# A change to a kernel

A Trainium2 kernel in raw Bass. Each change is traced through the code before it is run; then its result is given, and at the end why.

## The inputs

From the reference program:

~~~python
D_MODEL = 2048
BATCH = 1
SEQ = 256
DEPTH = 1
D_MIX = D_MODEL
D_POOL = D_MIX // 4
D_HYENA = 3 * D_MIX // 8
D_GMLP = D_MIX - D_POOL - D_HYENA
POOL_WINDOWS = (2, 4, 8, 16)
N_POOL_GROUPS = len(POOL_WINDOWS)
POOL_GROUP_DIM = D_POOL // N_POOL_GROUPS
HYENA_GROUP_DIM = 128
N_HYENA_GROUPS = D_HYENA // HYENA_GROUP_DIM
FILTER_BANDS = 16
FILTER_EMB = 1 + 2 * FILTER_BANDS
FILTER_HIDDEN = 64
DECAY_TARGET = 1e-2
FAST_DECAY_PCT = 0.3
SLOW_DECAY_PCT = 1.5
CHUNK = 128
GMLP_HEAD_DIM = 128
N_GMLP_HEADS = D_GMLP // GMLP_HEAD_DIM
D_IN_PROJ = D_POOL + 3 * D_HYENA + 2 * D_GMLP
D_FF = 5632
CONV_WIDTH = 3
RMS_EPS = 1e-6
LN_EPS = 1e-5
N_MIXERS = 4
Q_BLOCK = 128
EPS = 1e-6
FOX_HEADS = 16
FOX_HEAD_DIM = D_MODEL // FOX_HEADS
LRU_WIDTH = 2688
LRU_BLOCKS = 16
LRU_BLOCK_DIM = LRU_WIDTH // LRU_BLOCKS
CONV_WIDTH_2 = 4
LRU_C = 8.0
SB_HEADS = 16
SB_HEAD_DIM = D_MODEL // SB_HEADS
MLSTM_HEADS = 4
MLSTM_QK_DIM = D_MODEL // 2 // MLSTM_HEADS
MLSTM_CHUNK = 64
def setup_inputs(seed=0):
    out = dict(first_inputs(seed))
    for name, value in second_inputs(seed + 1).items():
        if name != "x":
            out[name + "_2"] = value
    return out
def setup_inputs(seed=0):
    import zlib
    import numpy as np
    out = dict(_drawn_inputs(seed))
    spreads = {}
    factors = {'pool_b': 2.668,
     'hy_short_b': 5.814,
     'hy_filt_freq1': 8.0,
     'hy_filt_freq2': 8.0,
     'gm_ln_b': 6.35,
     'ffn_conv_b': 3.434}
    for name, (base, spread) in spreads.items():
        noise = np.random.default_rng([zlib.crc32(name.encode()), seed]).standard_normal(out[name].shape)
        drawn = base * np.exp(spread * noise) if base else spread * noise
        out[name] = __import__('jax').numpy.asarray(drawn.astype(out[name].dtype))
    for name, factor in factors.items():
        out[name] = (out[name] * factor).astype(out[name].dtype)
    return out
~~~

## The kernel

This version passes the check below. Parts that the changes do not touch are left out, as marked.

~~~python
import math
from contextlib import ExitStack
import numpy as np
import concourse.bass as bass
from concourse import mybir
F = mybir.dt.float32
R = mybir.dt.float32r
ALU = mybir.AluOpType
ACT = mybir.ActivationFunctionType
AX = mybir.AxisListType
P = 128
T = 256
# ... lines 13 to 16 left out
HY = 768
NH = 16
# ... lines 19 to 23 left out
LN_EPS = 1e-5
NEG = -1e30
MAGIC = 12582912.0
TWO_PI = (6.28125, 0.0019350051879882812, 3.0199160296e-07)
VW = (D + NH) // 8
# ... lines 29 to 35 stand in the diff
IN_GROUPS = []
for _j in range(3):
    IN_GROUPS += [("x1", _j, 512 + HY + 256 * _j), ("v", _j, 512 + 2 * HY + 256 * _j)]
IN_GROUPS += [("gv", _j, 512 + 3 * HY + HY + 256 * _j) for _j in range(3)]
IN_GROUPS += [("x0", _j, 512 + 256 * _j) for _j in range(3)]
IN_GROUPS += [("pool", _j, 256 * _j) for _j in range(2)]
IN_GROUPS += [("gu", _j, 512 + 3 * HY + 256 * _j) for _j in range(3)]
# ... lines 43 to 86 left out
    FOX_PAIR[_kind, _j] = (4, 5) if (_kind, _j) == ("v", 7) else (0, 1) if (len(FOX_PAIR) - (len(FOX_PAIR) > 2)) % 2 == 0 else (2, 3)
V_ORDER = {7: 0, 0: 1, 1: 2, 2: 3, 3: 4, 4: 5, 5: 6, 6: 7}
ROWS = ((U_OUT, KD, (0, 1, 3, 2)), (U_DOWN, FF // P, (1, 0, 2, 3)), (U_FO, KD, (3, 0, 1, 2)), (U_W2, FF2 // P, (1, 0, 2, 3)))
ROW0 = (0, 16, 60, 76)
BANKS = ((4, 5), (6, 7), (0, 1), (2, 3))
# ... lines 92 to 98 stand in the diff
        def sem(name):
            return ctx.enter_context(nc.semaphore(name))
        raw = [sb(f"raw{i}", [P, UN]) for i in range(RAW)]
        whi = [sb(f"whi{i}", [P, UN], R) for i in range(RING)]
        wlo = [sb(f"wlo{i}", [P, UN], R) for i in range(RING)]
        hh = sb("hh", [P, KD, 2 * T], R)
        hhi, hlo = hh[:, :, 0:T], hh[:, :, T:2 * T]
        X = sb("X", [P, KD, T])
        M = sb("M", [P, 18560])
        cols = sb("cols", [P, NCOL])
        ident = sb("ident", [P, P])
        st = sb("st", [P, 80])
        onesr = sb("ones", [P, P], R)
        ones = onesr[:, :].bitcast(F)
# ... lines 113 to 119 stand in the diff
            if len(shape) == 2:
                v = v.rearrange("p (a b) -> p a b", a=shape[0])
            return v
        def col(name, i, p=P):
            return cols[0:p, COLS[name] + i:COLS[name] + i + 1]
        def piece(q):
            return X[:, 2 * q:2 * q + 2, :].rearrange("p c t -> p (c t)")
        actT = view(0, 4096, 16, T)
        CS = view(4096, 1024)
        Cm = CS[:, 0:512].rearrange("p (m t) -> p m t", m=2)
        Sm = CS[:, 512:1024].rearrange("p (m t) -> p m t", m=2)
        kA = view(5120, 1536, 2, HY)
        kB = view(6656, 1536, 2, HY)
        z = view(8192, 1536, 6, T)
        w3 = M[0:64, 9728:11264]
        decay = view(11264, 768, 2, 384)
        hs = view(12032, 768, 2, 384)
        hd = view(12800, 768, 2, 384)
        zT = view(9728, 1536, 2, HY)
        Pq = view(11264, 1536, 2, HY)
        Qq = view(12800, 1536, 2, HY)
        cx = view(14336, 1024, 4, T)
        tmp = view(15360, 1536, 4, 384)
        pp = view(16896, 1152, 4, 288)
        wpool = view(18048, 512, 4, P)
        fa, fn, fh, fe = (M[0:64, 16896 + 256 * i:17152 + 256 * i] for i in range(4))
        f1 = M[0:64, 17920:18048]
        Xf = X[:, :, :].rearrange("p c t -> p (c t)")
        Xt = Xf.rearrange("p (h f) -> p h f", h=2)
        V = Xf[:, 0:1536].rearrange("p (h c) -> p h c", h=2)
# ... lines 150 to 156 stand in the diff
        fv = view(13312, 512, 2, T)
        gfr = view(16384, D)
# ... lines 159 to 171 stand in the diff
        ytok, g1r = view(4096, 4096, 2, D), view(8192, D)
        mact = view(0, 64 * T, 64, T)
        ytail, g3r = view(0, 4096, 2, D), view(16384, D)
        rstd, rtot = st[:, 10:12], st[:, 30:32]
        mu, sq2, rln = st[:, 12:14], st[:, 14:16], st[:, 32:34]
# ... lines 177 to 180 left out
        acc, sqs = view(14336, 512), [view(512 * q, 512) for q in range(8)]
        SS = [st[:, a:a + 8] for a in (0, 48, 56)] * 2
        DROP = [(view(14848, 512), view(15360, 512))] * 3 + [(view(10496, 512), view(11008, 512)), (view(15360, 512), view(15872, 512)),
                                                             (view(4096, 512), view(4608, 512))]
        r_up, r_a, r_aq, r_b, r_y, r_2, r_4, r_t = (st[:, 64 + 2 * n:66 + 2 * n] for n in range(8))
        s_raw = [sem(f"s_raw{i}") for i in range(RAW)]
        s_hi, s_lo, s_unit = sem("s_hi"), sem("s_lo"), sem("s_unit")
# ... lines 188 to 195 stand in the diff
        s_gainf, s_gain1, s_gain3, s_xt, s_xg, s_yg = (sem(n) for n in ("s_gainf", "s_gain1", "s_gain3", "s_xt", "s_xg", "s_yg"))
        s_fmm, s_sine, s_fa, s_sin, s_f3, s_f3d, s_f4, s_f4e, s_zt, s_zte, s_dft, s_dftd, s_pq, s_idft, s_idftd = (
# ... lines 198 to 208 stand in the diff
        for w, groups in ((A["w_in"], IN_GROUPS), (A["w_out"], OUT_ORDER), (A["ffn_w_up"], UP_GROUPS), (A["ffn_w_down"], range(FF // P)),
                          (A["fox_w_in"], FOX_GROUPS), (A["fox_w_out"], range(KD)), (A["mlp_w1"], W1_GROUPS), (A["mlp_w2"], range(FF2 // P))):
            if isinstance(groups[0], int):
                units += [(w[g * P:(g + 1) * P, :], 1, D) for g in groups]
                continue
            for i in range(2 * len(groups)):
                g, half = (i % 2, i // 2) if i < 4 else (i // 2, i % 2)
                n = VW if groups[g][0] == "v" and w is A["fox_w_in"] else 256
# ... lines 217 to 221 left out
        def row_input(stage, c):
            if stage == 0:
                return (s_pd, c + 1) if c < 4 else (s_idftd, 2 * (c - 4) + 2) if c < 10 else (s_mixd, c - 9)
            return ((s_fact, c + 1), (s_pvt, VALUES_ORDER.index(c) + 1 if c < 16 else 0), (s_m2, c + 1))[stage - 1]
        def hycols(blk):
            return [col("hyw", w * 18 + blk) for w in range(3)], col("hyb", blk)
# ... lines 228 to 239 left out
        def sync(e):
# ... lines 241 to 248 left out
            e.dma_start(X[:, 0:4, :], A["x"][:, 0:4, :]).then_inc(s_x[0], 16)
            load(0)
            e.dma_start(X[:, 4:8, :], A["x"][:, 4:8, :]).then_inc(s_x[1], 16)
            load(1)
            e.dma_start(X[:, 8:12, :], A["x"][:, 8:12, :]).then_inc(s_x[2], 16)
            e.dma_start(X[:, 12:16, :], A["x"][:, 12:16, :]).then_inc(s_x[3], 16)
            for i in range(2, NU):
                load(i)
            for q in range(0, 8, 2):
                j, h = QS[q]
                e.wait_ge(s_fd, q + 1)
                e.dma_start(out[:, h, 512 * j:512 * j + 512], Xt[:, h, 512 * j:512 * j + 512]).then_inc(s_outd, 16)
            e.wait_ge(s_outd, 4 * 16)
            e.wait_ge(s_outp, 4 * 16)
        def gpsimd(e):
            e.memset(ones, 1.0).then_inc(s_ones, 1)
            e.wait_ge(s_raw[1], 16)
            e.dma_start(ident[:, :], A["ident"]).then_inc(s_id, 16)
            for dst, src in ((fe[0:33, :], A["feat"]), (f1, A["filt"]), (w3, A["w3"]), (CS, A["cs"]), (wpool, A["pool_w"])):
                e.dma_start(dst, src).then_inc(s_const, 16)
            e.dma_start(decay, A["decay"][:, :, 0:384]).then_inc(s_decay, 16)
            e.wait_ge(s_sq, 8)
            e.wait_ge(s_lx, 16)
            for dst, src in ((lng, A["gm_ln_g"].partition_broadcast(P)), (lnb, A["gm_ln_b"].partition_broadcast(P)), (wsT, A["gm_w_sT"])):
                e.dma_start(dst, src).then_inc(s_ln, 16)
            e.dma_start(f1s[:, :], A["fscale"]).then_inc(s_fscale, 16)
            e.dma_start(edge[:, :], A["edge"]).then_inc(s_edge, 16)
            e.wait_ge(s_f3d, 9)
            e.dma_start(decay, A["decay"][:, :, 384:768]).then_inc(s_decay, 16)
            for i in range(4):
                m, n = i // 2, i % 2
                s = slice(n * 384, n * 384 + 384)
                e.wait_ge(s_dftd, 4 * i + 2)
                e.tensor_tensor(Pq[:, m, s], Pq[:, m, s], tmp[:, 2 * n, :], ALU.subtract).then_inc(s_pq, 1)
                e.wait_ge(s_dftd, 4 * i + 4)
                e.tensor_tensor(Qq[:, m, s], Qq[:, m, s], tmp[:, 2 * n + 1, :], ALU.add).then_inc(s_pq, 1)
            e.wait_ge(s_f4e, 8)
# ... lines 286 to 292 stand in the diff
            e.wait_ge(s_unit, U_UP)
            e.dma_start(gfr, A["gf_row"].partition_broadcast(P)).then_inc(s_gainf, 16)
            e.wait_ge(s_xg, 8)
# ... lines 296 to 307 stand in the diff
            e.dma_start(g3r, A["g3_row"].partition_broadcast(P)).then_inc(s_gain3, 16)
        def scalar(e):
            done = [0]
            def split(upto):
# ... lines 312 to 319 left out
            def sqrt_table():
                e.activation(st[:, 40:41], ones[:, 0:1], ACT.Sqrt)
            def high(q, gname):
                for c in (2 * q, 2 * q + 1):
                    e.activation(hhi[:, c, :], X[:, c, :], ACT.Copy, scale=col(gname, c)).then_inc(s_hx, 1)
# ... lines 325 to 331 left out
            def turned(stage, j, gname):
                e.wait_ge(s_xt, 4 * stage + j + 1)
                for i in range(4):
                    c = 4 * j + i
                    e.activation(hhi[:, c, :], bank[4 + 2 * (j % 2) + i // 2][:, i % 2 * T:i % 2 * T + T], ACT.Copy,
                                 scale=col(gname, c)).then_inc(s_hx, 1)
# ... lines 338 to 368 left out
            def values(h):
                b = 4 + h % 2 if h < 8 else 4 + h % 4
                e.wait_ge(s_pv, VALUES_ORDER.index(h) + 1)
                e.activation(actT[:, h, :], bank[b][:, 0:T], ACT.Copy).then_inc(s_pvt, 1)
            def side(i):
                for what, n in SIDE.get(i, ()):
# ... lines 375 to 395 left out
                    elif what == "norm_square":
                        e.wait_ge(s_mean, 4)
                        e.wait_ge(s_pq, 8)
                        for m in range(2):
                            e.activation(tmp[:, 0:2, :].rearrange("p a b -> p (a b)"), V[:, m, :], ACT.Square,
                                         accum_out=sq2[:, m:m + 1]).then_inc(s_nsq, 1)
                            e.wait_ge(s_nsq, m + 1)
                    elif what == "norm_root":
                        root(2, rln)
                    elif what == "pool":
                        e.wait_ge(s_unit, U_IN + 2 * (12 + n // 2) + 2)
                        e.wait_ge(s_pad, 4)
                        if n:
                            e.wait_ge(s_pg, (0, 6, 13, 21)[n])
# ... lines 410 to 422 left out
                    elif what == "first_out":
# ... lines 424 to 427 left out
                        e.activation(x, x, ACT.Copy, scale=r_a[:, h:h + 1]).then_inc(s_xout, 1)
                    elif what == "scores":
                        s = Sx[:, n % 4, :]
                        mx, sm = st[:, 22 + 2 * (n % 2):24 + 2 * (n % 2)], st[:, 26 + 2 * (n % 2):28 + 2 * (n % 2)]
                        e.wait_ge(s_scd, 4 * n + 4)
                        e.activation(s[:, 0:P], s[:, 0:P], ACT.Exp, bias=mx[:, 0:1], accum_out=sm[:, 0:1]).then_inc(s_ex, 1)
                        e.activation(s[:, P:384], s[:, P:384], ACT.Exp, bias=mx[:, 1:2], accum_out=sm[:, 1:2]).then_inc(s_ex, 1)
                    elif what == "turn":
                        e.wait_ge(s_tp, n + 1)
                        if 2 <= n < 8:
                            e.wait_ge(s_pv, n - 1)
                        e.activation(PT[:, n % 2 if n < 8 else n - 6, :], bank[6 + n % 2][:, 0:384], ACT.Copy).then_inc(s_pt, 1)
# ... lines 440 to 453 left out
            def rows(stage):
                u0, n, _ = ROWS[stage]
                for k in range(n - 1):
                    split(u0 + k + 2)
                    input_high(stage, k + 3)
# ... lines 459 to 470 left out
            e.dma_start(cols[:, :], A["cols"]).then_inc(s_col, 16)
            e.wait_ge(s_ones, 1)
# ... lines 473 to 486 left out
            for g, (kind, j, _) in enumerate(IN_GROUPS):
# ... lines 488 to 491 left out
                elif kind == "gv":
# ... lines 493 to 495 left out
                    for n in range(2):
                        e.activation(V[:, n, 256 * j:256 * j + 256], bank[b + n][:, 0:T], ACT.Gelu_apprx_tanh, scale=rstd[:, n:n + 1],
                                     accum_out=st[:, 16 + 3 * n + j:17 + 3 * n + j]).then_inc(s_gv, 1)
                elif kind == "gu":
                    e.wait_ge(s_unit, i + 2)
                    for n in range(2):
                        small_terms(b + n, actT[:, 10 + 2 * j + n, :]).then_inc(s_gus, 1)
                    for n in range(2):
                        u = actT[:, 10 + 2 * j + n, :]
                        e.wait_ge(s_ginr, 2 * j + n + 1)
                        e.activation(u, u, ACT.Gelu_apprx_tanh).then_inc(s_gelu, 1)
# ... lines 507 to 516 left out
            e.wait_ge(s_gf, 1)
            rows(1)
            joined(1, "g0")
            for g, (kind, j, _) in enumerate(FOX_GROUPS):
                i, pr = U_FOX + 2 * g, FOX_PAIR[kind, j]
                group(i, ahead=(kind, j) != ("v", 6))
                if kind == "v":
# ... lines 524 to 526 left out
                    for n, b in enumerate(pr):
                        e.activation(vt[:, n, VW * j:VW * j + w], bank[b][:, 0:w], ACT.Copy, scale=rtot[:, n:n + 1]).then_inc(s_v, 1)
                if kind != "v" and (kind, j) != ("q", 0):
                    for kd in ("q", "k") if (kind, j) == ("k", 0) else (kind,):
                        e.wait_ge(s_unit, group_done(U_FOX, 0 if kd != kind else g))
                        for n, b in enumerate(FOX_PAIR[kd, j]):
                            if j >= 2:
                                e.wait_ge(s_sc, 2 * j + n - 3)
                            small_terms(b, qk[:, 4 * (j % 2) + n + (2 if kd == "k" else 0), :]).then_inc(s_qks, 1)
                if kind == "v":
                    if j == 7:
                        e.wait_ge(s_gt, 3)
                        e.activation(lex, lna, ACT.Exp).then_inc(s_ga, 1)
                        e.wait_ge(s_gt, 4)
                        e.activation(lln, lu, ACT.Ln).then_inc(s_ga, 1)
# ... lines 542 to 566 left out
            for q in range(1, 8, 2):
                j, h = QS[q]
                e.wait_ge(s_fd, q + 1)
                e.dma_start(out[:, h, 512 * j:512 * j + 512], Xt[:, h, 512 * j:512 * j + 512]).then_inc(s_outp, 16)
        def vector(e):
            done = [0]
            def split(upto):
                while done[0] <= min(upto, NU - 1):
# ... lines 575 to 577 left out
                    e.tensor_tensor(wlo[i % RING][:, 0:n], raw[i % RAW][:, 0:n], whi[i % RING][:, 0:n].bitcast(F), ALU.subtract).then_inc(s_lo, 1)
                    done[0] += 1
            lows = [0]
            def low(q, gname):
                for c in (2 * q, 2 * q + 1):
                    lows[0] += 1
                    e.wait_ge(s_hx, lows[0])
                    e.scalar_tensor_tensor(hlo[:, c, :], X[:, c, :], col(gname, c), hhi[:, c, :].bitcast(F), ALU.mult, ALU.subtract).then_inc(s_lx, 1)
            def turned(j, gname):
                for i in range(4):
# ... lines 588 to 590 left out
                    e.scalar_tensor_tensor(hlo[:, c, :], bank[4 + 2 * (j % 2) + i // 2][:, i % 2 * T:i % 2 * T + T], col(gname, c),
                                           hhi[:, c, :].bitcast(F), ALU.mult, ALU.subtract).then_inc(s_lx, 1)
            def add_square(n):
# ... lines 594 to 596 left out
                e.tensor_tensor(acc, sqs[0] if n == 1 else acc, sqs[n], ALU.add).then_inc(s_sumd, 1)
            reds = [0]
            def reduced(stage, dst):
                reds[0] += 1
                e.wait_ge(s_ss, 8 * stage + 8)
                e.tensor_reduce(dst, SS[stage].rearrange("p (h j) -> p h j", h=2), AX.X, ALU.add).then_inc(s_red, 1)
# ... lines 603 to 611 left out
            def root(n, sums, scale, eps, dst):
                e.tensor_scalar(dst, sums, scale, eps, ALU.mult, ALU.add).then_inc(s_var, 1)
# ... lines 614 to 619 left out
            def input_low(stage, k):
# ... lines 621 to 627 left out
                e.tensor_tensor(hlo[:, row_slot(stage, k), :], src[:, c, :], hhi[:, row_slot(stage, k), :].bitcast(F), ALU.subtract).then_inc(s_alo, 1)
            def conv(kind, j, pair, done):
# ... lines 630 to 634 left out
                for n in range(2):
                    e.wait_ge(s_cvs, 2 * cg + n + 1)
                    e.tensor_tensor(tiles[n][3], bank[pair + n][:, 0:T], tiles[n][3], ALU.add).then_inc(s_cv0, 1)
# ... lines 638 to 640 left out
                for n, (ws, bias, dst, src) in enumerate(tiles):
                    e.wait_ge(s_cv1, 2 * cg + n + 1)
                    e.scalar_tensor_tensor(dst[:, 1:T], src[:, 0:T - 1], ws[0], dst[:, 1:T], ALU.mult, ALU.add).then_inc(s_cv2, 1)
                for n, (ws, bias, dst, src) in enumerate(tiles):
                    e.wait_ge(s_cv2, 4 * cg + n + 1)
                    e.scalar_tensor_tensor(dst[:, 0:T - 1], src[:, 1:T], ws[2], dst[:, 0:T - 1], ALU.mult, ALU.add).then_inc(s_cv2, 1)
            sines = [0]
            def sine(b, b_col, f_col):
# ... lines 649 to 651 left out
                e.tensor_scalar(fa, bank[b][0:64, 0:T], b_col, f_col, ALU.add, ALU.mult).then_inc(s_sine, 1)
                e.wait_ge(s_sine, at + 1)
                e.tensor_scalar(fn, fa, 1.0 / (2 * math.pi), MAGIC, ALU.mult, ALU.add).then_inc(s_sine, 1)
                e.wait_ge(s_sine, at + 2)
                e.tensor_scalar(fn, fn, -MAGIC, None, ALU.add).then_inc(s_sine, 1)
                for n, c in enumerate(TWO_PI):
                    e.wait_ge(s_sine, at + 3 + n)
                    e.scalar_tensor_tensor(fa, fn, -c, fa, ALU.mult, ALU.add).then_inc(s_sine, 1)
                e.wait_ge(s_sine, at + 6)
                e.tensor_scalar(fa, fa, 3.1415925, -3.1415925, ALU.min, ALU.max).then_inc(s_fa, 1)
            def filter3(n):
                for m in range(2):
# ... lines 664 to 674 left out
                    e.tensor_tensor(tmp[:, m, :], hs[:, m, :], hd[:, m, :], ALU.subtract).then_inc(s_f3d, 1)
                    e.tensor_tensor(tmp[:, 2 + m, :], hs[:, m, :], hd[:, m, :], ALU.add).then_inc(s_f3d, 1)
# ... lines 677 to 686 left out
            def idft(j):
                e.wait_ge(s_idft, j + 1)
                e.wait_ge(s_cv2, 4 * CONV["x0", j // 2] + 4)
                e.scalar_tensor_tensor(z[:, j, :], z[:, j, :], col("skip", j), bank[4 + j % 4][:, 0:T], ALU.mult, ALU.add).then_inc(s_idftd, 1)
                e.wait_ge(s_idftd, 2 * j + 1)
# ... lines 692 to 699 stand in the diff
                a0, cur, nxt, dd = pp[:, 0, :], pp[:, 0, :], pp[:, 1, :], cx[:, g, :]
                e.wait_ge(s_unit, U_IN + 2 * (12 + g // 2) + 2)
                e.wait_ge(s_pad, 4)
                e.wait_ge(s_edge, 16)
                if g:
                    e.wait_ge(s_pg, at)
                e.wait_ge(s_pgs, g + 1)
                e.tensor_tensor(a0[:, c:c + T], bank[g][:, 0:T], a0[:, c:c + T], ALU.add).then_inc(s_pg, 1)
                e.wait_ge(s_pg, at + 1)
                e.tensor_tensor(a0[:, c:c + T], a0[:, c:c + T], rb[:, :], ALU.mult).then_inc(s_pg, 1)
                at += 2
                for n in range(g + 1):
# ... lines 712 to 714 left out
                    e.wait_ge(s_pg, at)
                    e.tensor_tensor(nxt[:, e0:e1], cur[:, e0 + left:e1 + left], cur[:, e0 + right:e1 + right], ALU.add).then_inc(s_pg, 1)
                    at += 1
                    cur, nxt = nxt, pp[:, 2 - n % 2, :]
                e.wait_ge(s_pg, at)
                e.tensor_tensor(cur[:, c:c + 8], cur[:, c:c + 8], edge[:, 16 * g:16 * g + 8], ALU.mult).then_inc(s_pg, 1)
                e.tensor_tensor(cur[:, c + T - 8:c + T], cur[:, c + T - 8:c + T], edge[:, 16 * g + 8:16 * g + 16], ALU.mult).then_inc(s_pg, 1)
                e.wait_ge(s_pg, at + 2)
                e.scalar_tensor_tensor(dd, cur[:, c:c + T], 1.0 / (2 << g), a0[:, c:c + T], ALU.mult, ALU.subtract).then_inc(s_pg, 1)
# ... lines 724 to 738 left out
            def gates(pr):
                e.wait_ge(s_rr, 3)
                e.wait_ge(s_fox, 48)
                for n, b in enumerate(pr):
                    e.wait_ge(s_v, n + 1)
                    e.scalar_tensor_tensor(lfx3[:, n, :], bank[b][:, VW - NH:VW], rtot[:, n:n + 1], fb2[:, n, :], ALU.mult, ALU.add).then_inc(s_gt, 1)
                e.wait_ge(s_gt, 2)
                e.scalar_tensor_tensor(lna, lfx, -1.0, lfx, ALU.mult, ALU.min).then_inc(s_gt, 1)
                e.wait_ge(s_ga, 1)
                e.tensor_scalar(lu, lex, 1.0, None, ALU.add).then_inc(s_gt, 1)
                e.wait_ge(s_gt, 4)
                e.tensor_scalar(lum, lu, -1.0, None, ALU.add).then_inc(s_gt, 1)
                e.tensor_scalar(leq, lu, 1.0, None, ALU.is_equal).then_inc(s_gt, 1)
                e.wait_ge(s_gt, 6)
                e.tensor_tensor(lum, lum, leq, ALU.add).then_inc(s_gt, 1)
                e.wait_ge(s_gt, 7)
                e.reciprocal(lum, lum).then_inc(s_gt, 1)
                e.wait_ge(s_ga, 2)
                e.tensor_tensor(lln, lln, leq, ALU.add).then_inc(s_gt, 1)
                e.wait_ge(s_gt, 9)
                e.tensor_tensor(lln, lln, lex, ALU.mult).then_inc(s_gt, 1)
                e.wait_ge(s_gt, 10)
                e.tensor_tensor(lln, lln, lum, ALU.mult).then_inc(s_gt, 1)
                e.wait_ge(s_gt, 11)
                e.scalar_tensor_tensor(lln, lfx, 0.0, lln, ALU.min, ALU.subtract).then_inc(s_gt, 1)
# ... lines 764 to 775 stand in the diff
            def scores(h):
# ... lines 777 to 789 stand in the diff
            def divide(h):
                s = Sx[:, h % 4, :]
                sm = st[:, 26 + 2 * (h % 2):28 + 2 * (h % 2)]
                e.wait_ge(s_ex, 2 * h + 2)
                e.reciprocal(sm, sm).then_inc(s_dv, 1)
                e.wait_ge(s_dv, 3 * h + 1)
                e.tensor_scalar(s[:, 0:P], s[:, 0:P], sm[:, 0:1], None, ALU.mult).then_inc(s_dv, 1)
                e.tensor_scalar(s[:, P:384], s[:, P:384], sm[:, 1:2], None, ALU.mult).then_inc(s_dv, 1)
            def side(i):
                for what, n in SIDE.get(i, ()):
# ... lines 800 to 825 left out
                    elif what == "norm_mean":
                        e.wait_ge(s_gv, 6)
                        e.tensor_reduce(mu, st[:, 16:22].rearrange("p (h q) -> p h q", h=2), AX.X, ALU.add).then_inc(s_mean, 1)
                        e.wait_ge(s_mean, 1)
                        e.tensor_scalar(mu, mu, -1.0 / HY, None, ALU.mult).then_inc(s_mean, 1)
                        e.wait_ge(s_mean, 2)
                        for m in range(2):
                            e.tensor_scalar(V[:, m, :], V[:, m, :], mu[:, m:m + 1], None, ALU.add).then_inc(s_mean, 1)
                    elif what == "norm_root":
                        e.wait_ge(s_nsq, 2)
                        root(2, sq2, 1.0 / HY, LN_EPS, rln)
                    elif what == "norm_apply":
                        e.wait_ge(s_rcp, 2)
                        e.wait_ge(s_ln, 48)
                        for m in range(2):
                            e.scalar_tensor_tensor(V[:, m, :], V[:, m, :], rln[:, m:m + 1], lng, ALU.mult, ALU.mult).then_inc(s_napp, 1)
                            e.wait_ge(s_napp, 2 * m + 1)
                            e.tensor_tensor(V[:, m, :], V[:, m, :], lnb, ALU.add).then_inc(s_napp, 1)
# ... lines 844 to 847 left out
                    elif what == "pool_mix":
                        e.wait_ge(s_pm, n + 1)
                        e.wait_ge(s_cv2, 36)
                        e.tensor_scalar(actT[:, n, :], bank[4 + n][:, 0:T], col("poolb", n), col("pools", n), ALU.add, ALU.mult).then_inc(s_pd, 1)
# ... lines 852 to 880 left out
            def rows(stage):
                u0, n, _ = ROWS[stage]
                for k in range(n - 1):
                    split(u0 + k + 2)
                    input_low(stage, k + 3)
            def joined(stage, gname):
                def added(q):
# ... lines 888 to 890 left out
                    e.tensor_tensor(x, bank[BANKS[j][h]][:, :], x, ALU.add).then_inc(s_xsum, 1)
# ... lines 892 to 914 left out
            for g, (kind, j, _) in enumerate(IN_GROUPS):
# ... lines 916 to 925 left out
                elif kind == "gu":
                    e.wait_ge(s_unit, i + 2)
                    us = [actT[:, 10 + 2 * j + n, :] for n in range(2)]
                    for n in range(2):
                        e.wait_ge(s_gus, 2 * j + n + 1)
                        e.tensor_tensor(us[n], bank[b + n][:, 0:T], us[n], ALU.add).then_inc(s_gu, 1)
                    for n in range(2):
                        e.wait_ge(s_gu, 2 * j + n + 1)
# ... lines 934 to 951 left out
            e.tensor_tensor(g0c, g0c, gfc, ALU.mult).then_inc(s_gf, 1)
            e.wait_ge(s_gf, 1)
            rows(1)
            joined(1, "g0")
            def out_of_psum(kind, j, done):
# ... lines 957 to 959 left out
                for n, b in enumerate(FOX_PAIR[kind, j]):
                    e.wait_ge(s_qks, at + n + 1)
                    e.tensor_tensor(tiles[n], bank[b][:, 0:T], tiles[n], ALU.add).then_inc(s_qk0, 1)
                for n in range(2):
                    e.wait_ge(s_qk0, at + n + 1)
                    e.scalar_tensor_tensor(tiles[n], tiles[n], P ** -0.5 if kind == "q" else 1.0, rb[:, :], ALU.mult, ALU.mult).then_inc(s_qk, 1)
# ... lines 966 to 981 left out
            def behind_attention(q):
# ... lines 983 to 985 left out
                e.scalar_tensor_tensor(x, ytok[:, h, 512 * j:512 * j + 512], r_y[:, h:h + 1], x, ALU.mult, ALU.add).then_inc(s_xres, 1)
            e.wait_ge(s_gain1, 16)
            e.wait_ge(s_xout, 8)
# ... lines 989 to 1004 left out
            for g in range(len(W1_GROUPS)):
                group(U_W1 + 2 * g, ahead=g != len(W1_GROUPS) - 1)
                for k in (2 * g, 2 * g + 1):
                    e.wait_ge(s_ms, k + 1)
                    e.tensor_tensor(mact[:, k, :], bank[2 * (g % 3) + k % 2][:, 0:T], mact[:, k, :], ALU.add).then_inc(s_relu, 1)
# ... lines 1010 to 1024 left out
            for q, (j, h) in enumerate(QS):
                x = Xt[:, h, 512 * j:512 * j + 512]
                e.wait_ge(s_yg, 8 + q + 1)
                e.scalar_tensor_tensor(x, ytail[:, h, 512 * j:512 * j + 512], r_t[:, h:h + 1], x, ALU.mult, ALU.add).then_inc(s_fd, 1)
        def tensor(e):
# ... lines 1030 to 1039 left out
            def spread(n):
                e.wait_ge(s_dg, 2 * n)
                e.matmul(bank[7][:, 0:T], ones, dg[:, :, :].rearrange("p h t -> p (h t)"), start=True, stop=True).then_inc(s_bc, 1)
# ... lines 1043 to 1045 left out
            def values(h):
# ... lines 1047 to 1049 left out
                e.wait_ge(s_pt, h + 1)
                e.wait_ge(s_v, 10 if h < 8 else 12 if h < 10 else 14 if h in (10, 11, 15) else 16)
                if h >= 12:
                    e.wait_ge(s_pvt, VALUES_ORDER.index(h - 4) + 1)
                e.matmul(bank[b][:, 0:P], vt[:, 0, c], p[:, 0:P], start=True, stop=True)
                e.matmul(bank[b][:, P:T], vt[:, 0, c], p[:, P:T], start=True, stop=False)
# ... lines 1056 to 1088 stand in the diff
                        e.wait_ge(s_ones, 1)
                        e.wait_ge(s_sumd, 7)
                        e.matmul(bank[7][:, 0:T], ones, acc[:, 0:T], start=True, stop=False)
                        e.matmul(bank[7][:, 0:T], ones, acc[:, T:2 * T], start=False, stop=True).then_inc(s_tot, 1)
                    elif what == "up_r_out":
# ... lines 1094 to 1150 left out
                    elif what == "pool_mix":
                        e.wait_ge(s_pg, (6, 13, 21, 30)[n])
                        e.wait_ge(s_idftd, 2 * (4, 5, 2, 3)[n] + 1)
                        e.matmul(bank[4 + n][:, 0:T], wpool[:, n, :], cx[:, n, :], start=True, stop=True).then_inc(s_pm, 1)
                    elif what == "mix":
                        mix(n)
                    elif what == "sums":
                        e.wait_ge(s_gt, 12)
                        for h in range(2):
                            e.matmul(bank[5][0:16, 0:T], ln3[:, h, :], tri[:, h, :], start=(h == 0), stop=(h == 1)).then_inc(s_cum, 1)
                        for o in range(2):
                            for h in range(2):
                                e.matmul(bank[4][:, 32 * o:32 * o + NH], tri[:, h, o * P:o * P + P], ln3[:, h, :],
                                         start=(h == 0), stop=(h == 1)).then_inc(s_cum, 1)
                    elif what == "scores":
                        scores(n)
                    elif what == "turn":
                        e.wait_ge(s_dv, 3 * n + 3)
                        if n >= 2:
                            e.wait_ge(s_pt, n - 1)
                        for i in range(3):
                            t = e.transpose(bank[6 + n % 2][:, i * P:i * P + P], Sx[:, n % 4, i * P:i * P + P], ident[:, :])
                        t.then_inc(s_tp, 1)
# ... lines 1174 to 1207 left out
            def rows(stage, free):
                u0, n, order = ROWS[stage]
                for k in range(n):
                    u, s = u0 + k, row_slot(stage, k)
                    wh, wl = whi[u % RING], wlo[u % RING]
                    e.wait_ge(s_hi, u + 1)
                    e.wait_ge(s_alo, ROW0[stage] + k + 1)
                    if k < n - 1:
                        for j in order if k == 0 else range(4):
                            for h, b in enumerate(BANKS[j]):
                                if k == 0 and free[b]:
                                    e.wait_ge(*free[b])
                                e.matmul(bank[b][:, :], hhi[:, s, h * P:h * P + P], wh[:, 512 * j:512 * j + 512], start=k == 0, stop=False)
                                e.matmul(bank[b][:, :], hlo[:, s, h * P:h * P + P], wh[:, 512 * j:512 * j + 512], start=False, stop=False)
                        e.wait_ge(s_lo, u + 1)
                        for j in range(4):
                            for h, b in enumerate(BANKS[j]):
                                t = e.matmul(bank[b][:, :], hhi[:, s, h * P:h * P + P], wl[:, 512 * j:512 * j + 512], start=False, stop=False)
                        t.then_inc(s_unit, 1)
                        continue
                    e.wait_ge(s_lo, u + 1)
                    for j in range(4):
                        c = slice(512 * j, 512 * j + 512)
                        for h, b in enumerate(BANKS[j]):
                            o, tok = bank[b][:, :], slice(h * P, h * P + P)
                            e.matmul(o, hhi[:, s, tok], wh[:, c], start=False, stop=False)
                            e.matmul(o, hlo[:, s, tok], wh[:, c], start=False, stop=False)
                            e.matmul(o, hhi[:, s, tok], wl[:, c], start=False, stop=True).then_inc(s_unit if (j, h) == (3, 1) else s_row, 1)
                        if stage < 2 and j >= 2:
                            turn(stage, j - 2)
            def in_free(g, n):
                if g < 2:
                    return None
                kind, j, _ = IN_GROUPS[g - 2]
                if kind in ("x1", "v", "x0"):
                    return s_cv0, 2 * CONV[kind, j] + n + 1
                if kind == "gv":
                    return s_gv, 2 * j + n + 1
                if kind == "gu":
                    return s_gu, 2 * j + n + 1
                return s_pg, (0, 6, 13, 21)[2 * j + n] + 1
            for u, g, half in groups(U_IN, len(IN_GROUPS)):
                b = 2 * (g % 2)
# ... lines 1251 to 1257 stand in the diff
                return ((s_xsum, 5 + n), (s_xsum, 7 + n), (s_lx, 28))[g]
            for u, g, half in groups(U_UP, len(UP_GROUPS)):
                b = 2 * (g % 3)
                unit(u, half, (b, b + 1), [up_free(g, n) for n in range(2)], "w", 16 if g == 0 else None)
                if u == U_UP:
# ... lines 1263 to 1265 left out
            rows(1, [up_free(n_up + 1, 0), up_free(n_up + 1, 1), up_free(n_up + 2, 0), up_free(n_up + 2, 1), up_free(n_up, 0), up_free(n_up, 1),
                     None, (s_rb, 1)])
            def fox_free(g, n):
# ... lines 1269 to 1273 left out
                return (s_v, 2 * V_ORDER[j] + n + 1) if kind == "v" else (s_qk0, 4 * j + (2 if kind == "k" else 0) + n + 1)
# ... lines 1275 to 1305 left out
def shape_constants():
# ... lines 1307 to 1315 left out
    def rows(m):
        return m.reshape(2, P, -1).transpose(1, 0, 2)
# ... lines 1318 to 1321 left out
    for g, win in enumerate((2, 4, 8, 16)):
# ... lines 1323 to 1325 left out
        edge[g] = np.concatenate([ratio[:8], ratio[-8:]])
    p = np.arange(P)
    mask = np.zeros((P, T), np.float32)
    mask[:, P:][p[None, :] > p[:, None]] = NEG
    return {
        "feat": np.ascontiguousarray(feat.T),
        "decay": np.ascontiguousarray(rows(decay)),
        "cs": cs,
        "fscale": np.ascontiguousarray(fscale.reshape(2, P).T.astype(np.float32)),
        "edge": np.ascontiguousarray(np.broadcast_to(edge.reshape(1, -1), (P, 64))),
        "ident": np.eye(P, dtype=np.float32),
        "tri": np.ascontiguousarray(rows((n[:, None] <= n[None, :]).astype(np.float32))),
        "mask": mask,
    }
def kernel(**inputs):
    import concourse.bacc as bacc
    from concourse.bass_utils import run_bass_kernel_spmd
    g = {k: np.asarray(v) for k, v in inputs.items()}
# ... lines 1344 to 1358 stand in the diff
    fw = g["fox_w_in_2"][0]
    arrays = {
        "x": g["x"][0].T.reshape(KD, P, T).transpose(1, 0, 2), "xt": g["x"][0].reshape(2, P, D).transpose(1, 0, 2),
# ... lines 1362 to 1368 stand in the diff
        "fox_w_out": g["fox_w_out_2"][0], "mlp_w1": g["mlp_w1_2"][0], "mlp_w2": g["mlp_w2_2"][0],
    }
    arrays.update(shape_constants())
    nc = bacc.Bacc("TRN2", target_bir_lowering=False, num_devices=1)
    feeds, aps = {}, {}
    for name, a in arrays.items():
# ... lines 1375 to 1380 stand in the diff
~~~

## The check

Each version is built for the chip and then run in the instruction-level simulator with its race detector on. The run must end, and the outputs must be finite and agree with the reference within bounds. A version can fail by a data race, a semaphore race, a deadlock, NaN or inf, wrong values, a read of memory that it has not written, or a refusal by the build. The simulator fills memory that was never written with NaN and refuses most reads of bytes that still belong to an earlier tile.

## Change 1, to the kernel above

~~~diff
--- before.py
+++ after.py
@@ -29,7 +29,7 @@
 COLS = {}
 _at = 0
 for _name, _n in (("mix", 16), ("ffn", 16), ("g0", 16), ("g2", 16), ("hyw", 54), ("hyb", 18), ("skip", 6),
-                  ("poolb", 4), ("pools", 4), ("ffw", 264), ("ffb", 88), ("gf", 16), ("sel", 16), ("filt", 4)):
+                  ("poolb", 4), ("pools", 4), ("ffw", 264), ("ffb", 88), ("gf", 16), ("filt", 4)):
     COLS[_name] = _at
     _at += _n
 NCOL = _at
@@ -92,7 +92,7 @@
 QS = [(j, h) for j in range(4) for h in range(2)]
 def row_slot(stage, k):
     return (k - ROWS[stage][1]) % 16
-def two_block_program(nc, A, out):
+def two_block_program(nc, A, out, cum):
     with ExitStack() as ctx:
         def sb(name, shape, dt=F):
             return ctx.enter_context(nc.sbuf_tensor(name, shape, dt))
@@ -113,7 +113,6 @@
         rb = sb("rb", [P, T])
         f1s = sb("f1s", [P, 2])
         edge = sb("edge", [P, 64])
-        nck = sb("nck", [64, 2, T], R)
         bank = [ctx.enter_context(nc.psum_tensor(f"bank{i}", [P, 512], F)) for i in range(8)]
         def view(a, n, *shape):
             v = M[:, a:a + n]
@@ -150,7 +149,8 @@
         lng = Xf[:, 1536:2304]
         lnb = Xf[:, 2304:3072]
         wsT = Xf[:, 3072:3840].rearrange("p (e q) -> p e q", e=6)
-        bs6 = M[0:1, 5120:5888]
+        bsb = view(5120, HY)
+        mb = view(5888, 512, 2, T)
         fact = view(0, 44 * T, 44, T)
         fs = [view(11264 + 256 * i, 256) for i in range(4)]
         fg = view(12288, 1024, 4, T)
@@ -159,13 +159,13 @@
         dg = view(14336, T, 2, P)
         vt = view(4096, 4096, 2, D)
         qk = view(8192, 2048, 8, T)
-        cs2 = M[0:64, 10240:10496]
         Sx = view(10496, 1536, 4, 384)
         PT = view(12032, 3840, 10, 384)
         tri = view(16384, 512, 2, T)
         msk = view(16896, 256)
         lf = view(17152, 256)
         cT = M[0:16, 17408:17664]
+        cbs = view(17728, 768, 2, 384)
         ctok = view(17664, 2 * NH)
         fb2t = view(17664 + 2 * NH, 2 * NH)
         fb2 = fb2t.rearrange("p (h c) -> p h c", h=2)
@@ -188,8 +188,9 @@
         s_x = [sem(f"s_x{q}") for q in range(4)]
         s_col, s_id, s_const, s_decay, s_fscale, s_edge, s_ln, s_bs, s_again, s_fox = (
             sem(n) for n in ("s_col", "s_id", "s_const", "s_decay", "s_fscale", "s_edge", "s_ln", "s_bs", "s_again", "s_fox"))
-        s_outd, s_outp = sem("s_outd"), sem("s_outp")
-        s_ones, s_pad, s_zero = sem("s_ones"), sem("s_pad"), sem("s_zero")
+        s_outd, s_outp, s_cdram = sem("s_outd"), sem("s_outp"), sem("s_cdram")
+        s_cb = [sem(f"s_cb{n}") for n in range(4)]
+        s_ones, s_pad = sem("s_ones"), sem("s_pad")
         s_hx, s_lx, s_sq, s_sumd, s_tot = (sem(n) for n in ("s_hx", "s_lx", "s_sq", "s_sumd", "s_tot"))
         s_var, s_root, s_rcp, s_ttr, s_bytok = (sem(n) for n in ("s_var", "s_root", "s_rcp", "s_ttr", "s_bytok"))
         s_ss, s_red, s_rr, s_dg, s_bc, s_rb = (sem(n) for n in ("s_ss", "s_red", "s_rr", "s_dg", "s_bc", "s_rb"))
@@ -198,11 +199,11 @@
             sem(n) for n in ("s_fmm", "s_sine", "s_fa", "s_sin", "s_f3", "s_f3d", "s_f4", "s_f4e", "s_zt", "s_zte", "s_dft", "s_dftd", "s_pq", "s_idft", "s_idftd"))
         s_cvs, s_gus, s_pgs, s_qks, s_ms, s_ginr, s_relu = (sem(n) for n in ("s_cvs", "s_gus", "s_pgs", "s_qks", "s_ms", "s_ginr", "s_relu"))
         s_cv0, s_cvr, s_cv1, s_cv2, s_z, s_silu, s_fact = (sem(n) for n in ("s_cv0", "s_cvr", "s_cv1", "s_cv2", "s_z", "s_silu", "s_fact"))
-        s_gv, s_mean, s_nsq, s_napp, s_mix, s_mixd, s_gu, s_gelu, s_pg, s_pm, s_pd = (
-            sem(n) for n in ("s_gv", "s_mean", "s_nsq", "s_napp", "s_mix", "s_mixd", "s_gu", "s_gelu", "s_pg", "s_pm", "s_pd"))
+        s_gv, s_mean, s_nsq, s_napp, s_mix, s_mixb, s_mixd, s_gu, s_gelu, s_pg, s_pm, s_pd = (
+            sem(n) for n in ("s_gv", "s_mean", "s_nsq", "s_napp", "s_mix", "s_mixb", "s_mixd", "s_gu", "s_gelu", "s_pg", "s_pm", "s_pd"))
         s_ahi, s_alo, s_row, s_xsum = (sem(n) for n in ("s_ahi", "s_alo", "s_row", "s_xsum"))
-        s_gf, s_xout, s_v, s_gt, s_ga, s_cum, s_cumd, s_qk0, s_qk, s_nck, s_sc, s_scd, s_ex, s_dv, s_tp, s_pt, s_pv, s_pvt = (
-            sem(n) for n in ("s_gf", "s_xout", "s_v", "s_gt", "s_ga", "s_cum", "s_cumd", "s_qk0", "s_qk", "s_nck", "s_sc",
+        s_gf, s_xout, s_v, s_gt, s_ga, s_cum, s_cumd, s_qk0, s_qk, s_cbm, s_sc, s_scd, s_ex, s_dv, s_tp, s_pt, s_pv, s_pvt = (
+            sem(n) for n in ("s_gf", "s_xout", "s_v", "s_gt", "s_ga", "s_cum", "s_cumd", "s_qk0", "s_qk", "s_cbm", "s_sc",
                              "s_scd", "s_ex", "s_dv", "s_tp", "s_pt", "s_pv", "s_pvt"))
         s_xres, s_m2, s_fd = (sem(n) for n in ("s_xres", "s_m2", "s_fd"))
         units = []
@@ -286,7 +287,7 @@
             e.wait_ge(s_pq, 8)
             for i in range(4):
                 e.memset(pp[:, i, :], 0.0).then_inc(s_pad, 1)
-            e.dma_start(bs6, A["gm_b_s"]).then_inc(s_bs, 16)
+            e.dma_start(bsb, A["gm_b_row"].partition_broadcast(P)).then_inc(s_bs, 16)
             e.wait_ge(s_mix, 6)
             e.wait_ge(s_napp, 4)
             e.dma_start(Xt, A["xt"]).then_inc(s_again, 16)
@@ -296,12 +297,21 @@
             e.wait_ge(s_unit, U_FOX + 4)
             for dst, src in ((tri, A["tri"]), (msk, A["mask"]), (fb2t, A["fox_b2"])):
                 e.dma_start(dst, src).then_inc(s_fox, 16)
-            e.memset(cs2, 0.0).then_inc(s_zero, 1)
-            e.wait_ge(s_cumd, 5)
+            e.wait_ge(s_cumd, 1)
+            e.dma_start(cum[:, :], cT).then_inc(s_cdram, 16)
+            e.wait_ge(s_cdram, 16)
+            for n in range(4):
+                e.dma_start(actT[:, 4 * n:4 * n + 4, :].rearrange("p h t -> p (h t)"),
+                            cum[4 * n:4 * n + 4, :].rearrange("h t -> (h t)").partition_broadcast(P)).then_inc(s_cb[n], 16)
+            e.wait_ge(s_fox, 48)
             for h in range(NH):
+                b = cbs[:, h % 2, :]
+                if h % 4 == 0:
+                    e.wait_ge(s_cb[h // 4], 16)
                 if h >= 2:
-                    e.wait_ge(s_sc, h - 1)
-                e.tensor_scalar(nck[:, h % 2, :], cs2, col("sel", h, 64), None, ALU.mult).then_inc(s_nck, 1)
+                    e.wait_ge(s_scd, 4 * (h - 2) + 2)
+                e.tensor_tensor(b[:, 0:P], actT[:, h, 0:P], msk[:, P:T], ALU.add).then_inc(s_cbm, 1)
+                e.tensor_tensor(b[:, P:384], actT[:, h, :], msk, ALU.add).then_inc(s_cbm, 1)
             e.wait_ge(s_sc, NH)
             e.dma_start(g1r, A["g1_row"].partition_broadcast(P)).then_inc(s_gain1, 16)
             e.wait_ge(s_pvt, NH)
@@ -692,8 +702,14 @@
                 e.tensor_tensor(actT[:, 4 + j, :], actT[:, 4 + j, :], z[:, j, :], ALU.mult).then_inc(s_idftd, 1)
             def mix(j):
                 e.wait_ge(s_mix, j + 1)
+                e.wait_ge(s_bs, 16)
+                if j >= 2:
+                    e.wait_ge(s_mixd, j - 1)
+                e.tensor_tensor(mb[:, j % 2, :].rearrange("p (n q) -> p n q", n=2), bank[4 + j % 4][:, 0:T].rearrange("p (n q) -> p n q", n=2),
+                                bsb[:, j * P:j * P + P].unsqueeze(1).to_broadcast([P, 2, P]), ALU.add).then_inc(s_mixb, 1)
+                e.wait_ge(s_mixb, j + 1)
                 e.wait_ge(s_gelu, j + 1)
-                e.tensor_tensor(actT[:, 10 + j, :], bank[4 + j % 4][:, 0:T], actT[:, 10 + j, :], ALU.mult).then_inc(s_mixd, 1)
+                e.tensor_tensor(actT[:, 10 + j, :], mb[:, j % 2, :], actT[:, 10 + j, :], ALU.mult).then_inc(s_mixd, 1)
             pooled = [0]
             def pool_group(g):
                 c, at = 16, pooled[0]
@@ -764,12 +780,6 @@
             def sums():
                 e.wait_ge(s_cum, 2)
                 e.tensor_scalar(cT, bank[5][0:16, 0:T], -1.0, None, ALU.mult).then_inc(s_cumd, 1)
-                e.wait_ge(s_cumd, 1)
-                e.tensor_copy(nck[0:16, 0, :], cT).then_inc(s_cumd, 1)
-                e.wait_ge(s_cumd, 2)
-                e.wait_ge(s_zero, 1)
-                e.tensor_copy(cs2[0:16, :], nck[0:16, 0, :].bitcast(F)).then_inc(s_cumd, 1)
-                e.tensor_tensor(cs2[32:48, :], cT, nck[0:16, 0, :].bitcast(F), ALU.subtract).then_inc(s_cumd, 1)
                 e.wait_ge(s_cum, 6)
                 e.tensor_copy(ctok.rearrange("p (h c) -> p h c", h=2),
                               bank[4][:, 0:64].rearrange("p (h c) -> p h c", h=2)[:, :, 0:NH]).then_inc(s_cumd, 1)
@@ -777,13 +787,15 @@
                 s, b = Sx[:, h % 4, :], 4 + h % 2
                 mx = st[:, 22 + 2 * (h % 2):24 + 2 * (h % 2)]
                 e.wait_ge(s_sc, h + 1)
-                e.wait_ge(s_cumd, 5)
+                e.wait_ge(s_cumd, 2)
+                e.wait_ge(s_cbm, 2 * h + 2)
+                cb = cbs[:, h % 2, :]
                 if h >= 4:
                     e.wait_ge(s_tp, h - 3)
                 if h >= 2:
                     e.wait_ge(s_ex, 2 * h - 2)
-                e.scalar_tensor_tensor(s[:, 0:P], bank[b][:, 0:P], ctok[:, h:h + 1], msk[:, P:T], ALU.add, ALU.add).then_inc(s_scd, 1)
-                e.scalar_tensor_tensor(s[:, P:384], bank[b][:, P:384], ctok[:, NH + h:NH + h + 1], msk, ALU.add, ALU.add).then_inc(s_scd, 1)
+                e.scalar_tensor_tensor(s[:, 0:P], bank[b][:, 0:P], ctok[:, h:h + 1], cb[:, 0:P], ALU.add, ALU.add).then_inc(s_scd, 1)
+                e.scalar_tensor_tensor(s[:, P:384], bank[b][:, P:384], ctok[:, NH + h:NH + h + 1], cb[:, P:384], ALU.add, ALU.add).then_inc(s_scd, 1)
                 e.wait_ge(s_scd, 4 * h + 2)
                 e.tensor_reduce(mx[:, 0:1], s[:, 0:P], AX.X, ALU.max, negate=True).then_inc(s_scd, 1)
                 e.tensor_reduce(mx[:, 1:2], s[:, P:384], AX.X, ALU.max, negate=True).then_inc(s_scd, 1)
@@ -1056,33 +1068,27 @@
                 e.matmul(bank[b][:, P:T], vt[:, 1, c], p[:, T:384], start=False, stop=True).then_inc(s_pv, 1)
             def mix(j):
                 b = 4 + j % 4
-                e.wait_ge(*((s_pd, j + 1) if j < 4 else (s_mixd, j - 3)))
+                e.wait_ge(*((s_pd, j + 1) if j < 4 else (s_mixb, j - 3)))
                 if j == 0:
                     e.wait_ge(s_napp, 4)
                     e.wait_ge(s_ln, 48)
-                    e.wait_ge(s_bs, 16)
                 for n in range(2):
-                    o = bank[b][:, n * P:n * P + P]
-                    e.matmul(o, V[:, n, j * P:j * P + P], wsT[:, j, :], start=True, stop=False)
-                    t = e.matmul(o, ones[0:1, :], bs6[0:1, j * P:j * P + P], start=False, stop=True)
-                    if n:
-                        t.then_inc(s_mix, 1)
+                    t = e.matmul(bank[b][:, n * P:n * P + P], V[:, n, j * P:j * P + P], wsT[:, j, :], start=True, stop=True)
+                t.then_inc(s_mix, 1)
             def scores(h):
                 sl, b = 4 * ((h // 2) % 2) + h % 2, 4 + h % 2
                 qT, kT = qk[:, sl, :], qk[:, sl + 2, :]
                 e.wait_ge(s_qk, 4 * (h // 2) + 3 + h % 2)
-                e.wait_ge(s_nck, h + 1)
+                if h < 2:
+                    e.wait_ge(s_cumd, 2)
                 if 2 <= h < 10:
                     e.wait_ge(s_pvt, h - 1)
                 elif h >= 10:
                     e.wait_ge(s_scd, 4 * (h - 2) + 2)
                 for i in range(2):
                     w = P * (i + 1)
-                    o = bank[b][:, P * i:P * i + w]
-                    e.matmul(o, qT[:, i * P:i * P + P], kT[:, 0:w], start=True, stop=False)
-                    t = e.matmul(o, onesr[0:64, :], nck[:, h % 2, 0:w], start=False, stop=True)
-                    if i:
-                        t.then_inc(s_sc, 1)
+                    t = e.matmul(bank[b][:, P * i:P * i + w], qT[:, i * P:i * P + P], kT[:, 0:w], start=True, stop=True)
+                t.then_inc(s_sc, 1)
             def side(i):
                 for what, n in SIDE.get(i, ()):
                     if what == "total":
@@ -1251,7 +1257,7 @@
                 unit(u, half, (b, b + 1), [in_free(g, n) for n in range(2)], "h" if IN_GROUPS[g][0] == "gv" else "w", 0 if g == 0 else None)
             for j in LAST_MIX:
                 mix(j)
-            rows(0, [in_free(18, 0), in_free(18, 1), in_free(17, 0), in_free(17, 1), (s_mixd, 5), (s_mixd, 6), (s_mixd, 3), (s_mixd, 4)])
+            rows(0, [in_free(18, 0), in_free(18, 1), in_free(17, 0), in_free(17, 1), (s_mixb, 5), (s_mixb, 6), (s_mixb, 3), (s_mixb, 4)])
             def up_free(g, n):
                 if g >= 3:
                     return s_cv0, 2 * CONV[UP_GROUPS[g - 3][0:2]] + n + 1
@@ -1344,15 +1350,13 @@
     def cols(a):
         return np.asarray(a).reshape(-1, P).T
     ng = g["norm_g_2"][0]
-    sel = np.zeros((P, NH), np.float32)
-    sel[0:NH] = sel[32:32 + NH] = np.eye(NH)
     rows64 = np.zeros((P, 4), np.float32)
     for i, name in enumerate(("b1", "freq1", "b2", "freq2")):
         rows64[0:64, i] = g["hy_filt_" + name][0]
     packed = np.concatenate([
         cols(g["norm_mix"][0]), cols(g["norm_ffn"][0]), cols(ng[0]), cols(ng[2]), cols(g["hy_short_w"][0]), cols(g["hy_short_b"][0]),
         cols(g["hy_skip"][0]), cols(g["pool_b"][0]), cols(g["pool_scale"][0]), cols(g["ffn_conv_w"][0]), cols(g["ffn_conv_b"][0]),
-        cols(g["norm_final"]), sel, rows64], axis=1)
+        cols(g["norm_final"]), rows64], axis=1)
     filt = np.zeros((64, 128), np.float32)
     filt[0:33, 0:64] = g["hy_filt_w1"][0]
     filt[:, 64:128] = g["hy_filt_w2"][0]
@@ -1362,7 +1366,7 @@
         "gf_row": g["norm_final"], "g1_row": ng[1], "g3_row": ng[3], "cols": packed, "filt": filt, "w3": g["hy_filt_w3"][0],
         "pool_w": g["pool_w"][0].transpose(1, 0, 2),
         "gm_ln_g": g["gm_ln_g"][0], "gm_ln_b": g["gm_ln_b"][0],
-        "gm_w_sT": g["gm_w_s"][0].transpose(2, 0, 1), "gm_b_s": g["gm_b_s"][0].reshape(1, -1),
+        "gm_w_sT": g["gm_w_s"][0].transpose(2, 0, 1), "gm_b_row": g["gm_b_s"][0].reshape(-1),
         "w_in": g["w_in"][0], "w_out": g["w_out"][0], "ffn_w_up": g["ffn_w_up"][0], "ffn_w_down": g["ffn_w_down"][0],
         "fox_w_in": fw,
         "fox_b2": np.broadcast_to(np.concatenate([g["fox_b_f_2"][0]] * 2)[None, :], (P, 2 * NH)),
@@ -1375,6 +1379,7 @@
         feeds["in_" + name] = np.ascontiguousarray(a)
         aps[name] = nc.dram_tensor("in_" + name, a.shape, mybir.dt.from_np(a.dtype), kind="ExternalInput").ap()
     out = nc.dram_tensor("out_0", (P, 2, D), F, kind="ExternalOutput").ap()
-    two_block_program(nc, aps, out)
+    cum = nc.dram_tensor("cum", (NH, T), F, kind="Internal").ap()
+    two_block_program(nc, aps, out, cum)
     r = run_bass_kernel_spmd(nc, [feeds], core_ids=[0])
     return np.ascontiguousarray(r.results[0]["out_0"].transpose(1, 0, 2).reshape(T, D))[None]
~~~

### Trace

1. The diff, in order.
- `sel` leaves `COLS`; the program takes a DRAM tensor `cum`; `nck` and `cs2` go.
- `bs6` becomes `bsb` (M 5120..5888, all partitions); `mb` is new (5888..6400); `cbs` is new (17728..18496).
- Semaphores: `s_cdram`, four `s_cb`, `s_mixb` and `s_cbm` are new; `s_zero` and `s_nck` go.
- gpsimd: broadcast bias load; `cT` to DRAM and back into `actT`, then two mask adds per head into `cbs`.
- vector: `mix` adds the bias, then multiplies; `sums` loses three steps; `scores` adds `cb` in place of `msk`.
- tensor: the bias matmul and the `nck` matmul go; bank waits move to `s_mixb`; `rows(0)` uses `s_mixb`.
- Host: `packed` loses `sel`, `gm_b_row` is flat, `cum` is (16, 256) Internal.

2. Columns. `COLS` now ends `gf` 16, `filt` 4; `packed` ends `cols(norm_final), rows64`. The order agrees, and `NCOL` shrinks by the 16 columns removed. The reader `col("sel", h, 64)` is removed in the same diff.

3. Who still owns `bsb` and `mb`? Both lie in `kA` (5120..6656). The bias DMA follows `e.wait_ge(s_pq, 8)`, whose last increment follows `s_dftd` 16, so the filter products are finished. The vector engine writes `mb` after `e.wait_ge(s_bs, 16)`, so it inherits that order. The next tenant is `fact` (0..11264), in the up projection. `rows(0)` comes before it and needs `s_mixd` up to 6 for its inputs (`row_input` gives `c - 9`, 6 at c=15), so the last `mb` read is over.

4. `mix` by hand.
- j=0: tensor waits `s_pd` 1 and fills bank 4, two matmuls each start and stop on disjoint 128-column halves, `s_mix` 1. Vector waits `s_mix` 1 and `s_bs` 16, writes `mb[0]`, `s_mixb` 1, waits it, waits `s_gelu` 1, multiplies, `s_mixd` 1.
- j=2: `s_mixd` 1 guards `mb[0]`, whose reader was j=0. Exact.
- j=4: tensor waits `s_mixb` 1, the read of bank 4 for j=0. Exact.
- j=5: tensor waits `s_mixb` 2 for bank 5; vector waits `s_mixd` 4, meaning j=3 has read `mb[1]`.
The second matmul's `start` clears the bits over the whole bank, as the Trainium skill (PSUM) says, but the first half has no further accumulation and keeps its data.

5. Are the banks free for `rows(0)`? The list gives bank 4 `s_mixb` 5 (j=4), bank 5 `s_mixb` 6 (j=5), bank 6 `s_mixb` 3 (j=2), bank 7 `s_mixb` 4 (j=3). The multiply no longer reads PSUM, so `s_mixb` is the right counter for each.

6. Bias meaning. Formerly `ones[0:1,:]` times `bs6` row added bs[j,q] to each partition and both halves. `bsb[:, j*P:j*P+P].unsqueeze(1)` broadcast to [128, 2, 128] adds the same value. One PSUM input and one SBUF input is legal for the vector engine. Does the tensor engine lose an order it needed with `s_bs`? It guarded only `bs6`; `s_napp` 4 and `s_ln` 48 remain for V and `wsT`. The `Xt` reload still follows `s_mix` 6, which the last matmul of j=5 carries.

7. Round trip of `cT`. Vector writes `cT`, `s_cumd` 1; gpsimd waits 1, sends [16,256] to `cum`, waits `s_cdram` 16, and only then issues the four reads. The Trainium skill (DMA) says an issuing queue does not order dependent DMAs and that the full count does; the wait is present. Each read has its own semaphore and takes 4 rows × 256 = 1024 values to match `actT[:, 4n:4n+4, :]`. n=0 covers heads 0..3, n=3 covers 12..15.

8. Is `actT` (0..4096) idle at that point? Former tenants are `fact` slots 0..15. gpsimd has passed `s_unit` U_FOX+4, so the matmuls of `rows(1)` and the splits that fed them are done. Later writers are `values(h)` on scalar: head h needs `s_pt`, hence transpose, divide, exp, and `s_scd` of h, which needs `s_cbm` 2h+2, both gpsimd reads of `actT[:, h, :]`. The group DMA precedes them by `s_cb[h // 4]`. `vt` starts at 4096, no overlap.

9. `cbs` bytes. `ctok` ends at 17696 and `fb2t` at 17728, so `cbs` begins where they end; 18496 is under 18560. It overlaps the `gfr` tail (up to 18432) and `wpool`. gpsimd passes `s_xg` 8 before the fox constants, the counter that goes with the gain multiplication; its incrementing lines are left out, but `tri` already lands in `gfr` after the same wait. `wpool` was read in the input phase. `lfx` and its companions have hidden definitions; `lf` is 17152..17408. `g3r` overwrites this area after `s_pvt` 16, past all score reads.

10. `cbs` slots. h=0: waits `s_cb[0]`, writes slot 0, `s_cbm` 1 and 2; vector waits 2. h=2: gpsimd waits `s_scd` 2, both reads for h=0. h=7: waits `s_scd` 22, head 5's reads (20 plus 2). h=15: waits `s_cb[3]` reached at h=12, and `s_scd` 54; vector waits `s_cbm` 32. No cycle: each head of additions depends only on the scores two heads back.

11. Can `msk` be read early on gpsimd? `e.wait_ge(s_fox, 48)` stands before the loop. gpsimd operands are all SBUF, legal for it.

12. Values of the scores. Before: qk − c_key (from `nck`), plus `ctok`, plus mask. After: (qk + ctok) + (−c_key + mask). `cT` is the negated sum, `b[:, 0:P]` takes keys 0..127 with `msk[:, P:T]`, `b[:, P:384]` takes all 256 keys with the whole mask. Same terms in fp32; masked entries stay near −1e30, finite, and exp gives 0.

13. Score banks without `s_nck`. For h<2 the tensor engine waits `s_cumd` 2; increment 1 is the read of bank 5, increment 2 the read of bank 4, and `sums` now has exactly these two. h=2 waits `s_pvt` 1, h=9 `s_pvt` 8, h=10 `s_scd` 34, as before. `qk` still has its `s_qk` wait. Any `s_cumd` wait above 2 in the unprinted lines cannot be checked; all printed ones were changed to 1 or 2.

14. Resources: six more semaphores net; SBUF shrinks by `nck` and 16 columns.

15. Weighing: every count fits its consumer. The riskiest new access is the DRAM bounce into `actT`, closed by `e.wait_ge(s_cdram, 16)` and `s_cb`, with reuse closed by `e.wait_ge(s_cbm, 2 * h + 2)`. What remains is unseen tenants of the borrowed ranges in M. The forecast is that it passes.

Verdict before the run: it passes the check (chance of passing: 86 in 100).

### Result

The version passed the check. It also gave the right result on a Trainium2 chip.

## Why change 1 passed

A near version failed with a data race:

~~~text
PsumBankConflict: PSUM bank conflict (core 0): PE WRITE(bank4) and the earlier DVE READ(bank4) both use PSUM bank 4, partitions 0-31, and nothing orders them: the earlier instruction is DVE instruction #982 and engine PE is only synchronized with DVE instructions through #980.
Prior Instruction I-5931 : DVE TensorCopy wait:S[s_cum]>=6 out=[dt.float32@M_set+17664:[[18560, 128], [1, 32]]] in=[dt.float32@bank4_set:[[512, 128], [32, 2], [1, 16]]]  update:S[s_cumd]++1
[cut]
~~~

From that version to this one:

~~~diff
--- before.py
+++ after.py
@@ -1080,4 +1080,6 @@
                 qT, kT = qk[:, sl, :], qk[:, sl + 2, :]
                 e.wait_ge(s_qk, 4 * (h // 2) + 3 + h % 2)
+                if h < 2:
+                    e.wait_ge(s_cumd, 2)
                 if 2 <= h < 10:
                     e.wait_ge(s_pvt, h - 1)
~~~

The easiest place to break is PSUM bank 4 when attention begins. `sums` reads the cumulative sums out of banks 5 and 4, and `scores(0)` and `scores(1)` then write banks 4 and 5.

In the passing kernel before the change, this order was indirect. The tensor engine waited `e.wait_ge(s_nck, h + 1)`, and gpsimd raised `s_nck` only after `e.wait_ge(s_cumd, 5)`, the fifth increment being the `ctok` copy that reads bank 4. The change deletes that chain. The new `s_cbm` does not replace it, because only the vector engine waits on it.

The line that holds is `e.wait_ge(s_cumd, 2)` under `if h < 2:`. `sums` now makes two increments: the `cT` read of bank 5, then the `ctok` copy from bank 4. The value 2 covers both.

The near version lacks just these two lines. Its message names DVE #982, a TensorCopy waiting `S[s_cum]>=6` and raising `s_cumd`, which is that copy. PE was synchronized only through #980. The PE writer is not identified; likely it is the first matmul of `scores(0)`.

The rule comes from the message, and the Trainium skill's PSUM page agrees: two engines on one bank and quadrant must be ordered. The near version on a chip: not run.

The trace in hindsight. Step 13 decided it: it matched both `s_cumd` increments to banks 5 and 4 and found the tensor wait. It did not spell out the old chain from `s_nck` to `s_cumd` 5.

Step 14 is false: "six more semaphores net". Seven are added (`s_cdram`, four `s_cb`, `s_mixb`, `s_cbm`) and two removed (`s_zero`, `s_nck`), so five net.

Steps 8 and 9 listed tenants incompletely: `sqs` also uses 0..4096, and `pp`, `fe` and `f1` also overlap the start of `cbs`. Step 9 rested on the left-out increments of `s_xg`. Step 13 left open any unprinted `s_cumd` wait above 2. The pass settles these doubts for the simulator; the separate chip run gave the right result.

Step 15 called the DRAM bounce riskiest; the near run shows the bank 4 reuse was the tested one.

To carry over. When a change deletes a semaphore that a tensor-engine write waited on, list every earlier PSUM read which that wait ordered through another engine, and check that the tensor engine now waits for each such read before it writes the bank.
